# A change to a kernel

A Trainium2 kernel in raw Bass. Each change is traced through the code before it is run; then its result is given, and at the end why.

## The inputs

From the reference program:

~~~python
D_MODEL = 2048
BATCH = 1
SEQ = 256
DEPTH = 1
HEAD_DIM = 128
BRANCH_W = D_MODEL // 2
N_BRANCH = 3
NSA_HEADS = BRANCH_W // HEAD_DIM
NSA_KV_HEADS = NSA_HEADS // 4
NSA_GROUP = NSA_HEADS // NSA_KV_HEADS
CMP_BLOCK = 32
CMP_STRIDE = 16
SEL_BLOCK = 64
SEL_TOPK = 16
WINDOW = 512
Q_BLOCK = 128
SEL_QCHUNK = 16
SB_HEADS = BRANCH_W // HEAD_DIM
HG_DK = 128
HG_DV = 128
HG_HEADS = BRANCH_W // HG_DV
HG_CHUNK = 64
D_FF = 256 * ((8 * D_MODEL // 3 + 255) // 256)
CONV_W = 3
REL_BUCKETS = 32
REL_MAX_DIST = 128
EPS = 1e-6
NEG = -1e30
TINY = 1e-30
NSA_Q = NSA_HEADS * HEAD_DIM
NSA_KV = NSA_KV_HEADS * HEAD_DIM
NSA_GATE = 3 * NSA_HEADS
SB_W = SB_HEADS * HEAD_DIM
HG_KW = HG_HEADS * HG_DK
HG_VW = HG_HEADS * HG_DV
SPLIT_SIZES = (NSA_Q,) + (NSA_KV,) * 6 + (NSA_GATE,) + (SB_W,) * 3 + (HG_KW, HG_KW, HG_VW, HG_VW, N_BRANCH * D_MODEL)
IN_COLS = sum(SPLIT_SIZES)
N_HEADS = 4
BRANCH_WIDTH = N_HEADS * HEAD_DIM
N_BRANCHES = 4
DIFF_DIM = HEAD_DIM // 2
IDX_HEADS = 16
def setup_inputs(seed=0):
    out = dict(first_inputs(seed))
    for name, value in second_inputs(seed + 1).items():
        if name != "x":
            out[name + "_2"] = value
    return out
def setup_inputs(seed=0):
    import zlib
    import numpy as np
    out = dict(_drawn_inputs(seed))
    spreads = {}
    factors = {'norm_attn': 3.96,
     'nsa_q_gain': 8.0,
     'nsa_k_gain': 8.0,
     'cmp_pos': 8.0,
     'rel_bias': 7.347,
     'hg_norm_gain': 8.0,
     'norm_ffn': 4.158,
     'conv_b': 4.206,
     'diff_lq1_2': 64.0,
     'diff_lk1_2': 6.183,
     'diff_lq2_2': 42.048,
     'diff_lk2_2': 31.096,
     'diff_subln_w_2': 42.788,
     'norm_w_2': 3.713,
     'fox_b_f_2': 8.0}
    for name, (base, spread) in spreads.items():
        noise = np.random.default_rng([zlib.crc32(name.encode()), seed]).standard_normal(out[name].shape)
        drawn = base * np.exp(spread * noise) if base else spread * noise
        out[name] = jnp.asarray(drawn.astype(out[name].dtype))
    for name, factor in factors.items():
        out[name] = (out[name] * factor).astype(out[name].dtype)
    return out
~~~

## The kernel

This version passes the check below. Parts that the changes do not touch are left out, as marked.

~~~python
from contextlib import ExitStack
import math
import concourse.bass as bass
import numpy as np
from concourse import mybir
F32 = mybir.dt.float32
F32R = mybir.dt.float32r
I32 = mybir.dt.int32
ALU = mybir.AluOpType
ACT = mybir.ActivationFunctionType
AX = mybir.AxisListType.X
T = 256
P = 128
D = 2048
KT = D // P
# ... lines 16 to 30 left out
SEG = 384
# ... lines 32 to 105 left out
C_EPS = 0
C_ID = C_EPS + 1
C_NEG1, C_LE, C_SBM = (C_ID + i * P for i in range(1, 4))
C_HGM = C_SBM + SEG
C_GT = C_HGM + 7 * P
C_ROW = C_GT + P
N_CONST = C_ROW + 1
# ... lines 113 to 125 left out
def build(nc, wstream, xT_d, const_d, vec_d, tab_d, hot_d, out):
    bias_d = nc.dram_tensor("bias_scratch", (N_BROW, P, PITCH), F32, kind="Internal").ap()
    row_d = nc.dram_tensor("row_scratch", (N_BROW, SEG), F32, kind="Internal").ap()
    x1_d = nc.dram_tensor("x1_scratch", (P, KT, T), F32, kind="Internal").ap()
    x2_d = nc.dram_tensor("x2_scratch", (P, KT, T), F32, kind="Internal").ap()
    gate_d = nc.dram_tensor("gate_scratch", (6, 4, 2, P, 512), F32, kind="Internal").ap()
    with ExitStack() as ctx:
        base = (nc.sbuf_base + 63) // 64 * 64
        TILE = T * 4
# ... lines 135 to 140 left out
        top = [o_small]
        def at(name, shape, offset, dt=F32):
            return nc.alloc_sbuf_tensor_at(name, shape, dt, offset=offset)
        def small(name, cols, dt=F32):
            t = at(name, [P, cols], top[0], dt)
            top[0] += (cols * 4 + 31) // 32 * 32
# ... lines 147 to 154 left out
        SCR = at("scratch", [P, KT * T], o_ar + 76 * TILE)
        XT = at("XT", [P, KT, T], o_ar + 76 * TILE)
        GL = at("GL", [P, KT * T], o_hl)
        XV = [[at(f"XV{i}{j}", [P, 8, P], o_ar + a * TILE, F32R) for j, a in enumerate(two)] for i, two in enumerate(((8, 72), (12, 16)))]
# ... lines 159 to 164 left out
        SCRR = at("scratch_r", [P, KT * T], o_ar + 76 * TILE, F32R)
# ... lines 166 to 177 left out
        XG = [XT, A[:, 72:88, :], GL[:, :].rearrange("p (k t) -> p k t", t=T), XT2]
        U_STEP = (16, 32, 36)
        UX = [at(f"UX{i}", [P, KT + d, T], o_ar + a * TILE, F32R) for i, (a, d) in enumerate(zip((40, 24, 8), U_STEP))]
        UH = [u[:, 0:KT, :] for u in UX]
        UL = [u[:, d:d + KT, :] for u, d in zip(UX, U_STEP)]
# ... lines 183 to 189 stand in the diff
        tab = small("tab", N_BROW)
        btile = [small(f"btile{i}", SEG) for i in range(2)]
        rstd = small("rstd", T)
        o_gates = top[0]
# ... lines 194 to 197 left out
        sc = small("sc", 32)
        st = small("st", 32)
# ... lines 200 to 205 left out
        top8 = small("top8", 16)
        lam = small("lam", 16)
        gring = [[SCR[:, 3072 + t * 512:3584 + t * 512] for t in range(2)], [A[:, 56:58, :].rearrange("p a t -> p (a t)"), at("gates_vc", [P, 2 * T], o_gates)[:, :]]]
        assert top[0] <= nc.sbuf_usable_end, (top[0], nc.sbuf_usable_end)
        sqsum, sqt = gates, vc
        def C(c, n=P):
            return cst[:, c:c + n]
        ones, ident = ones_r[:, :].bitcast(F32), C(C_ID)
        gps = [ctx.enter_context(nc.psum_tensor(f"gemm{i}", [P, 512], F32)) for i in range(2)]
        M = ctx.enter_context(nc.psum_tensor("mix", [P, 6, 512], F32))
        OUT_AT = (0, 2, 4, 8, 12, KT)
        def token_half(h):
            return slice(h * P, h * P + P)
        sums = [M[:, b, 0:T] for b in (5, 5, 0, 5)]
        def early_bank(r, j):
# ... lines 221 to 241 left out
        def gate_blocks(g):
            k = (g - B_G) // 4
            first = B_G + 16 * (k // 4) + 8 * (k % 4 // 2) + k % 2
            return slice(first, first + 8, 2) if B_G <= g < B_Y else slice(g, g + 4)
# ... lines 246 to 269 left out
 att_s att_logit att_max att_exp att_p att_pt att_ptc att_o att_out
 head_sq sum_hi head_ss head_ln head_rstd""".split()
# ... lines 272 to 280 left out
        class Step:
            def __init__(self, eng, sem):
                self.eng, self.sem, self.n, self.it, self.per = eng, sem, 0, 0, 0
            def mark(self, ins):
                ins.then_inc(self.sem, 1)
                self.n += 1
                return ins
            def hold(self):
                self.eng.wait_ge(self.sem, self.n + self.it * self.per)
            def link(self, ins):
                self.mark(ins)
                self.hold()
# ... lines 293 to 311 left out
        def fourth(k):
            return slice(k * 512, k * 512 + 512)
# ... lines 314 to 336 left out
        LAST = slice(KT - 4, KT)
# ... lines 338 to 368 left out
            o = (V_ATTN, V_FFN, V_N2, V_FIN)[r]
            return vec[:, o + c:o + c + 1] if isinstance(c, int) else vec[:, bass.ds(c + o, 1)]
        def sb_buf(h):
            o = (h % 2) * 4 * SEG
            return [SCR[:, o + i * SEG:o + (i + 1) * SEG] for i in range(4)]
# ... lines 374 to 379 stand in the diff
        @block.sync
        def _(sp):
            def load(n, slot):
                g = group_of(n) if isinstance(n, int) else None
                if g is None:
# ... lines 385 to 393 left out
            def reload(n, slot, turn, i, j):
# ... lines 395 to 425 left out
            sp.dma_start(cst[:, C_ID:], const_d[:, C_ID:]).then_inc(s["const_in"], 16)
# ... lines 427 to 450 left out
            for h in range(2):
                for k, (a, b) in enumerate(zip(OUT_AT, OUT_AT[1:])):
# ... lines 453 to 457 left out
        def _(pool):
# ... lines 459 to 482 left out
            def quarter(k):
                return slice(4 * k, 4 * k + 4)
# ... lines 485 to 514 left out
            for half, done in enumerate((8, 16)):
                pool.wait_ge(s["xd_done"], done)
                h = slice(8 * half, 8 * half + 8)
# ... lines 518 to 543 left out
        def _(pe):
            def mm3(ps, w, mh, ml, slot, first, last, **kw):
                pe.matmul(ps, whi[slot][:, w], mh, start=first, stop=False, **kw)
                pe.matmul(ps, whi[slot][:, w], ml, start=False, stop=False, **kw)
                return pe.matmul(ps, wlo[slot][:, w], mh, start=False, stop=last, **kw)
# ... lines 549 to 558 left out
            def cols(t):
                return slice(t * P, (t + 1) * P)
# ... lines 561 to 575 left out
            def project(n0, count, mh, ml, fresh=None):
                u0 = use(n0)
                def body(n, slot, turn, i, j):
# ... lines 579 to 618 left out
            def unit_block(ps, n, k0, total, xh, xl):
# ... lines 620 to 622 left out
                for t in range(2):
                    bank = ps[t].rearrange("p (c f) -> p c f", c=4)
# ... lines 625 to 630 left out
            def merged_turn(sem, done, free, mg, u, banks):
# ... lines 632 to 634 left out
                for t in range(2):
                    for c in range(4):
                        o, to = u * 1024 + t * 512 + c * P, (c % 2) * T + t * P
                        ins = turn(banks[c // 2][:, to:to + P], mg[:, o:o + P])
# ... lines 639 to 655 left out
            def pair(n0, sem, marks, mh, mx, between=None, after=None):
                u0 = use(n0)
                pe.wait_ge(s["evac_done"], u0 - 1)
                for part, (count, ks) in enumerate(marks):
                    pe.wait_ge(sem, count)
                    for b in range(2):
                        if part == 0:
# ... lines 663 to 665 left out
                        if part == len(marks) - 1:
# ... lines 667 to 669 left out
                        if after and after[0] == (part, b):
# ... lines 671 to 688 left out
            def norm_sums(r):
                bank = sums[r]
                if r != 0:
                    pe.wait_ge(s["acc_ready"], r)
                    ins = pe.matmul(bank, ones, sqsum[:, :], start=True, stop=r != 2)
                if r in (0, 2):
                    pe.wait_ge(s["ones_in"], 1)
                    pe.wait_ge(s["sq_sum"], 5 if r == 0 else 8)
                    ins = pe.matmul(bank, ones, SQ[r][:, 0, :], start=r == 0, stop=True)
# ... lines 698 to 708 left out
                    ins = group(early_bank(r, j), range(KT), KT, cols, lambda k: UH[r][:, k, :], lambda k: ux(r, k), n % RING)
                    ins.then_inc(s["gemm_done"], 1)
            def sum_parts(bank, hi, lo):
                pe.matmul(bank, ones_r[:, :], hi, start=True, stop=False)
# ... lines 713 to 718 stand in the diff
            def piece(n, q):
                pe.wait_ge(*piece_done("lo", n, q))
                if n:
                    ins = group(early_bank(0, n), range(4 * q, 4 * q + 4), KT, cols, lambda k: UH[0][:, k, :], lambda k: ux(0, k), n)
# ... lines 723 to 732 left out
            for h in range(2):
                pe.wait_ge(*half_done("lo", h))
# ... lines 735 to 754 left out
            for b in range(6):
                c = slice(b * 512, (b + 1) * 512)
                ins = sum_parts(M[:, b, :], nsa_hi[:, c], SCRR[:, c])
# ... lines 758 to 780 left out
            for j in range(2):
                ins = turn(M[:, 5, j * 30:j * 30 + 30], SCR[0:30, 768 + j * P:768 + (j + 1) * P], 30)
# ... lines 783 to 792 left out
            advance(1)
            pe.wait_ge(s["head_sq"], 2)
            pe.matmul(M[:, 0, 0:30], ones, gl[:, 0:30], start=True, stop=True).then_inc(s["head_ss"], 1)
            advance(1)
            pe.wait_ge(s["cmp_ready"], 1)
# ... lines 798 to 804 stand in the diff
                pe.matmul(M[:, 0, 0:T + 16], q1, KB[:, g, :], start=True, stop=True)
                pe.matmul(M[:, 0, T + 16:SEG + 32], q0, KB[:, g, 0:P + 16], start=True, stop=True)
                pe.matmul(M[:, 1, 0:T], q1, A[:, 16 + g, :], start=True, stop=True)
                pe.matmul(M[:, 1, T:SEG], q0, A[:, 16 + g, 0:P], start=True, stop=True).then_inc(s["att_s"], 1)
            nsa_scores(0)
            for h in range(HEADS):
                g = h // 4
# ... lines 812 to 821 stand in the diff
                    nsa_scores(h + 1)
                advance(1)
                pe.wait_ge(s["att_ptc"], h + 1)
                if h:
                    pe.wait_ge(s["att_out"], h)
# ... lines 827 to 841 left out
            for h in range(HEADS):
# ... lines 843 to 847 left out
                for part in sb_parts(h):
                    pe.matmul(M[:, b, 0:SEG], negge[:, :], part, start=False, stop=False, skip_group_check=True)
                pe.matmul(M[:, b, P:T], C(C_NEG1), lm[:, T:SEG], start=False, stop=True,
# ... lines 851 to 862 left out
            for lv in range(8):
                if lv == 0:
# ... lines 865 to 868 left out
                    for b in range(4):
                        c = slice(b * 512, (b + 1) * 512)
                        ins = sum_parts(M[:, 2 + b, :], diag_hi[:, c], SCRR[:, c])
# ... lines 872 to 877 left out
                for h in range(HEADS):
                    w = slice(h * P, h * P + P)
# ... lines 880 to 887 left out
            for h in range(HEADS):
                o, w = M[:, h // 2, (h % 2) * T:(h % 2) * T + T], slice(h * P, h * P + P)
# ... lines 890 to 895 left out
            for b in range(4):
                c = slice(b * 512, (b + 1) * 512)
# ... lines 898 to 969 left out
            for t in range(2):
                ins = turn(M[:, 4, t * 32:t * 32 + 20], A[64:84, 56, t * P:t * P + P], 20, 64)
# ... lines 972 to 974 left out
            pe.matmul(M[:, 5, 0:2], ones, lam[:, 0:2], start=True, stop=True).then_inc(s["fox_mm"], 1)
# ... lines 976 to 978 left out
            le = C(C_LE)
            ls = lsf[:, 24:32]
            pe.matmul(M[:, 4, 0:4], le, ls[:, 0:4], start=True, stop=True)
            pe.matmul(M[:, 4, 4:8], ones, ls[:, 0:4], start=True, stop=False)
# ... lines 983 to 986 left out
            for h in range(HEADS2):
# ... lines 988 to 990 left out
                pe.matmul(o[:, P:T], l0, ones, start=True, stop=False)
# ... lines 992 to 995 left out
            for h in range(IDX_HEADS):
                r = slice(64 * (h % 2), 64 * (h % 2) + 64)
# ... lines 998 to 1006 left out
            def scores(i):
                kind, h = i // HEADS2, i % HEADS2
                b0 = (0, 36, 24, 12)[kind]
                for c in range(2 if kind == 2 else 1):
                    r = slice(64 * c, 64 * c + 64) if kind == 2 else slice(0, P)
# ... lines 1012 to 1015 left out
            scores(0)
            advance(TOPK_STEPS)
            for i in range(4 * HEADS2):
                kind, h = i // HEADS2, i % HEADS2
# ... lines 1020 to 1029 stand in the diff
                if i == 3 * HEADS2:
                    pe.wait_ge(s["head_sq"], 4)
                    for b in range(2):
                        c = slice(b * 512, (b + 1) * 512)
                        ins = sum_parts(M[:, 4 + b, :], diff_hi[:, c], SCRR[:, c])
# ... lines 1035 to 1070 left out
            def turn_last(t):
                pe.wait_ge(s["fin_copy"], t + 1)
                for c in range(4):
                    ins = turn(gps[t][:, c * P:c * P + P], last_tok[t][:, c * P:c * P + P])
# ... lines 1075 to 1083 left out
            for c in range(4):
                pe.matmul(M[:, 1, c * P:c * P + P], XT2[:, KT - 4 + c, token_half(1)], ident, start=c == 0, stop=False, is_transpose=True)
# ... lines 1086 to 1091 left out
            pe.matmul(M[:, 2, 0:P], ones, sqt[:, token_half(0)], start=True, stop=True).then_inc(s["ss_ready"], 1)
# ... lines 1093 to 1097 left out
            pe.matmul(M[:, 5, 0:1], sqsum[:, token_half(1)], ones[:, 0:1], start=True, stop=True).then_inc(s["ss_ready"], 1)
            pe.wait_ge(s["rstd_ready"], 5)
            pe.matmul(M[:, 3, 0:P], rstd[:, P:P + 1].to_broadcast([P, P]), ident, start=True, stop=True).then_inc(s["fin_row"], 1)
            turn_last(1)
        @block.scalar
        def _(act):
            me = Step(act, s["act_step"])
            f = act.activation
            def split(n, slot, turn):
                if isinstance(n, int) and group_of(n) == B_V0:
                    act.wait_ge(v0_sem(slot), 32)
                act.wait_ge(raw_in[slot], (turn + 1) * 16)
                f(whi[slot][:, :], raw[slot][:, :], ACT.Copy).then_inc(s["hi_ready"], 1)
            def ahead(n, slot, turn):
# ... lines 1112 to 1114 left out
                if isinstance(n, int) and n + AHEAD == N_BLOCKS - 1:
                    hi, full = whi[s2 % RING], raw[s2 % RING]
                    act.wait_ge(half_in, 48)
                    f(last_half(hi[:, :], 0), last_half(full[:, :], 0), ACT.Copy).then_inc(s["hi_piece"], 1)
                    act.wait_ge(raw_in[s2 % RING], (turn + s2 // RING + 1) * 16)
                    f(last_half(hi[:, :], 1), last_half(full[:, :], 1), ACT.Copy).then_inc(s["hi_ready"], 1)
                    return
                split(n + AHEAD, s2 % RING, turn + s2 // RING)
            def plain(n0, count, take=None):
                def body(n, slot, turn, i, j):
                    ahead(n, slot, turn)
                    if take:
                        take(n, (use(n0) + j) % 2, i, j, turn - (n0 + j) // RING)
# ... lines 1128 to 1150 left out
            def high(r, k):
                act.wait_ge(s["hp_ready"], 4 * r + k + 1)
                c = slice(4 * k, 4 * k + 4)
# ... lines 1154 to 1171 left out
            def high_piece(n, q):
                act.wait_ge(piece_sem(n, q), 16)
                f(whi[n][:, fourth(q)], raw[n][:, fourth(q)], ACT.Copy).then_inc(piece_done("hi", n, q)[0], 1)
# ... lines 1175 to 1191 left out
            for h in range(2):
                act.wait_ge(raw_in[3] if h else half_in, 16)
                c = slice(1024 * h, 1024 * h + 1024)
                f(whi[3][:, c], raw[3][:, c], ACT.Copy).then_inc(half_done("hi", h)[0], 1)
# ... lines 1196 to 1246 left out
            SE = SCR[:, 0:768]
# ... lines 1248 to 1251 left out
            def nsa_exps(h):
                act.wait_ge(s["att_max"], h + 1)
                seg = [SE[:, 0:T], SE[:, SEG:SEG + T], SE[:, T:SEG], SE[:, SEG + T:768], sc[:, 0:15], sc[:, 16:23]]
# ... lines 1255 to 1258 left out
            for h in range(HEADS):
                advance(2)
                act.wait_ge(s["att_pt"], h + 1)
# ... lines 1262 to 1402 left out
            def hi(pair, b):
# ... lines 1404 to 1474 left out
            for i in range(4 * HEADS2):
                b0 = (0, 36, 24, 12)[i // HEADS2]
                advance(2)
                act.wait_ge(s["att_pt"], HEADS + i + 1)
# ... lines 1479 to 1533 left out
        def _(dve):
            me = Step(dve, s["dve_step"])
            tt, ts, stt = dve.tensor_tensor, dve.tensor_scalar, dve.scalar_tensor_tensor
            def split(n, slot, turn):
                dve.wait_ge(s["hi_ready"], n + 1)
                if isinstance(n, int) and n == N_NSA - 1:
                    w = whi[slot][:, :].rearrange("p (k c) -> p k c", c=P)
                    r = raw[slot][:, :].rearrange("p (k c) -> p k c", c=P)
                    tt(w[:, :, 32:56], r[:, :, 0:24], w[:, :, 0:24].bitcast(F32), ALU.subtract).then_inc(s["lo_ready"], 1)
                    return
                tt(wlo[slot][:, :], raw[slot][:, :], whi[slot][:, :].bitcast(F32), ALU.subtract).then_inc(s["lo_ready"], 1)
            def ahead(n, slot, turn):
# ... lines 1546 to 1548 left out
                if isinstance(n, int) and n + AHEAD == N_BLOCKS - 1:
                    for h in range(2):
                        hi, lo, full = (last_half(v[s2 % RING][:, :], h) for v in (whi, wlo, raw))
                        dve.wait_ge(s["hi_ready"] if h else s["hi_piece"], N_BLOCKS if h else 11)
                        tt(lo, full, hi.bitcast(F32), ALU.subtract).then_inc(s["lo_ready"] if h else s["lo_piece"], 1)
# ... lines 1554 to 1645 left out
            def fold(d, a, done):
                tt(d[:, 0:a, :], d[:, 0:a, :], d[:, a:2 * a, :], ALU.add).then_inc(s["sq_sum"], 1)
                if a > 1:
                    dve.wait_ge(s["sq_sum"], done)
            def normed(r, k, sem):
                c = slice(4 * k, 4 * k + 4)
                if r == 0:
                    for i in range(4 * k, 4 * k + 4):
                        ins = stt(NM[0][:, i, :], XT[:, i, :], gain(0, i), rstd[:, :], ALU.mult, ALU.mult)
# ... lines 1655 to 1657 left out
            def low(r, k):
                dve.wait_ge(s["hh_ready"], 4 * r + k + 1)
                c = slice(4 * k, 4 * k + 4)
                tt(HL[:, c, :], NM[r][:, c, :], HH[:, c, :].bitcast(F32), ALU.subtract).then_inc(s["h_ready"], 1)
            def early_low(r, count, c):
                dve.wait_ge(s["xg_h"], count)
                tt(pick_tiles(UL[r], c), pick_tiles(XG[r], c), pick_tiles(UH[r], c).bitcast(F32), ALU.subtract).then_inc(s["xg_l"], 1)
            def pick_tiles(view, c):
                return view[:, c, :] if isinstance(c, slice) else pick_tile(view, c)
            def early(r, n0, take):
                if r:
                    ahead(n0, n0 % RING, n0 // RING)
                if r == 2:
                    dve.wait_ge(s["sq_ready"], 6)
                    for i, a in enumerate((4, 2, 1)):
# ... lines 1673 to 1692 left out
            def square_up(r, x, i):
                me.hold()
                me.link(tt(sqsum[:, :], sqsum[:, :], sqt[:, :], ALU.add))
                me.mark(tt(sqt[:, :], x, x, ALU.mult))
                if isinstance(i, int) and i == KT - 1:
                    summed(r)
                ins = ts(pick_tile(XG[r], i), x, gain(r, i), None, ALU.mult)
                if r == 1 or r == 2 and i % 4 == 3:
                    ins.then_inc(s["xg_ready"], 1)
            def no_squares():
                dve.memset(sqt[:, :], 0.0)
                me.mark(dve.memset(sqsum[:, :], 0.0))
            def summed(r):
                me.hold()
                tt(sqsum[:, :], sqsum[:, :], sqt[:, :], ALU.add).then_inc(s["acc_ready"], 1)
            def rest(dst, src, hi, n):
                dve.wait_ge(s["sum_hi"], n)
                return tt(dst, src, hi.bitcast(F32), ALU.subtract)
# ... lines 1711 to 1713 left out
            dve.memset(ones, 1.0)
            dve.memset(cst[:, C_EPS:C_EPS + 1], EPS).then_inc(s["ones_in"], 1)
            dve.wait_ge(s["gains_in"], 16)
            def low_piece(n, q):
                dve.wait_ge(*piece_done("hi", n, q))
                c = fourth(q)
                tt(wlo[n][:, c], raw[n][:, c], whi[n][:, c].bitcast(F32), ALU.subtract).then_inc(piece_done("lo", n, q)[0], 1)
            def x_low(i):
                dve.wait_ge(*x_done("xg_h", "x_high", i))
                stt(UL[0][:, i, :], XT[:, i, :], gain(0, i), UH[0][:, i, :].bitcast(F32), ALU.mult, ALU.subtract
# ... lines 1724 to 1735 left out
            for h in range(2):
                dve.wait_ge(*half_done("hi", h))
                c = slice(1024 * h, 1024 * h + 1024)
                tt(wlo[3][:, c], raw[3][:, c], whi[3][:, c].bitcast(F32), ALU.subtract).then_inc(half_done("lo", h)[0], 1)
            def add_squares(k):
# ... lines 1741 to 1743 left out
                tt(SQ[0][:, 0:4, :], SQ[0][:, 0:4, :], SQ[0][:, 4 * k:4 * k + 4, :], ALU.add).then_inc(s["sq_sum"], 1)
# ... lines 1745 to 1754 left out
            at[0] = EARLY[0]
            advance(B_V0 + 3 - EARLY[0])
            values(0, 3)(at[0], None, 0, 0)
            ahead(at[0], at[0] % RING, at[0] // RING)
# ... lines 1759 to 1764 stand in the diff
            advance(1)
            tt(SCR[:, 0:2048], tiles(0, 8), tiles(0, 8), ALU.mult)
            tt(SCR[:, 2048:2560], tiles(12, 14), tiles(12, 14), ALU.mult)
            me.mark(tt(SCR[:, 2560:3072], tiles(16, 18), tiles(16, 18), ALU.mult))
            advance(1)
            me.hold()
            rest(SCRR[:, 0:3072], SCR[:, 0:3072], nsa_hi[:, :], 1).then_inc(s["head_sq"], 1)
            advance(1)
            for j in range(2):
                src = tiles(8 + 2 * j, 10 + 2 * j).rearrange("p (g t) -> p g t", g=KV)
                dst = blkF[:, j, :, 0:30].rearrange("p l (g n) -> p l g n", g=KV)
                for g in range(KV):
                    for lh in range(2):
                        view = src[:, g, 16 * lh:16 * lh + 16 * N_CMP].rearrange("p (n l) -> p l n", l=16)
                        pos = vec[:, V_POS + j * CMP_L + 16 * lh:V_POS + j * CMP_L + 16 * lh + 16]
                        ins = tt(dst[:, 16 * lh:16 * lh + 16, g, :], view, pos.unsqueeze(2).to_broadcast([P, 16, N_CMP]), ALU.add)
                ins.then_inc(s["blk_f"], 1)
            advance(1)
            for j in range(2):
                dve.wait_ge(s["blk_h"], j + 1)
                tt(blkX[:, j, :, 32:64], blkF[:, j, :, :], blkX[:, j, :, 0:32].bitcast(F32), ALU.subtract).then_inc(s["blk_l"], 1)
            advance(3)
            dve.wait_ge(s["head_rstd"], 1)
            for a, b, g in ((0, 8, V_QG), (12, 14, V_KG + 1), (16, 18, V_KG + 2)):
# ... lines 1789 to 1792 left out
                ins = stt(d, x, vec[:, g:g + 1], r, ALU.mult, ALU.mult)
# ... lines 1794 to 1801 left out
            me.link(tt(x, x, M[0:30, 0, 0:T], ALU.add))
            me.link(tt(x2, x, x, ALU.mult))
            me.link(ts(x2, x2, 0.044715, 1.0, ALU.mult, ALU.add))
# ... lines 1805 to 1813 left out
            for c, (t, k) in enumerate(((1, 1), (1, 2), (0, 1), (0, 2), (1, 0), (0, 0))):
                if c == 5:
                    ins = ts(g6[:, :, c], gv[:, t, :, k], cst[:, C_ROW:C_ROW + 1], None, ALU.mult)
# ... lines 1817 to 1820 left out
            me.mark(dve.memset(sc[:, :], 0.0))
# ... lines 1822 to 1824 left out
            stt(KB[:, :, 0:15], pair[0], vec[:, V_KG:V_KG + 1], pair[1], ALU.mult, ALU.mult).then_inc(s["cmp_ready"], 1)
            me.hold()
            advance(1)
            SE = SCR[:, 0:768]
            def nsa_logits(h):
# ... lines 1830 to 1832 left out
                stt(SE[:, 0:T], M[:, 0, 16:T + 16], SCALE, bt[:, 0:T], ALU.mult, ALU.add)
                stt(SE[:, T:SEG], M[:, 0, T + 32:SEG + 32], SCALE, bt[:, T:SEG], ALU.mult, ALU.add)
                stt(SE[:, SEG:768], M[:, 1, 0:SEG], SCALE, bt[:, :], ALU.mult, ALU.add)
                stt(sc[:, 0:15], M[:, 0, 0:15], SCALE, bt[:, 31:T:16], ALU.mult, ALU.add)
                stt(sc[:, 16:23], M[:, 0, T + 16:T + 23], SCALE, bt[:, T + 31:SEG:16], ALU.mult, ALU.add).then_inc(s["att_logit"], 1)
                dve.wait_ge(s["att_logit"], h + 1)
                se = SE.rearrange("p (b c) -> p b c", b=2)
                max_rows(st[:, 16:18], se[:, :, 0:T])
                max_rows(st[:, 18:20], se[:, :, T:SEG])
                max_rows(st[:, 20:21], sc[:, 0:15])
                me.link(max_rows(st[:, 21:22], sc[:, 16:23]))
                ts(st[:, 0:6], st[:, 16:22], -1.0, None, ALU.mult).then_inc(s["att_max"], 1)
            nsa_logits(0)
            for h in range(HEADS):
                dve.wait_ge(s["att_exp"], h + 1)
                if at[0] == V_GROUPS[2] + 3:
# ... lines 1849 to 1857 stand in the diff
                    nsa_logits(h + 1)
                advance(1)
            dve.wait_ge(s["evac_done"], use(B_HG))
            ts(tiles(20, 28), tiles(20, 28), SCALE, None, ALU.mult).then_inc(s["sb_q"], 1)
            def logs(h):
                ln, rz, lm = sb_buf(h)[0:3]
                dve.wait_ge(s["sb_lg"], h + 1)
                hi, lo = sb_parts(h)
                me.link(tt(lm, rz, ln, ALU.add))
                tt(hi, lm, cst[:, C_SBM:C_SBM + SEG], ALU.mult)
                me.link(tt(lm, lm, cst[:, C_SBM:C_SBM + SEG], ALU.mult))
                tt(lo, lm, hi.bitcast(F32), ALU.subtract).then_inc(s["sb_lm"], 1)
# ... lines 1870 to 1872 left out
            for h in range(HEADS):
                aa = sb_buf(h)[3]
                dve.wait_ge(s["sb_a"], h + 1)
                stt(aa, aa, 3e38, cst[:, C_SBM:C_SBM + SEG], ALU.min, ALU.mult).then_inc(s["sb_am"], 1)
                if h + 1 < HEADS:
                    logs(h + 1)
                if h in (4, 6):
                    t = h // 2 - 2
                    dve.wait_ge(s["gemm_done"], B_HG + 24)
                    me.mark(dve.tensor_copy(by_head(HQ[:, t * HALF:(t + 1) * HALF]), heads_of(tiles(44, 52), t)))
# ... lines 1883 to 1885 left out
            for t in range(2):
                ins = stt(by_head(HF[:, t * HALF:(t + 1) * HALF]), heads_of(tiles(52, 60), t), 0.0, heads_of(SCR[:, 0:2048], t),
                          ALU.min, ALU.subtract)
            me.link(ins)
            def to_seam(lv):
                m = 1 << lv
                if lv == 7:
                    ends = by_head(HF[:, 0:HALF])[:, :, P - 1:P].to_broadcast([P, HEADS, P])
                    ins = tt(by_head(KS), ends, by_head(HF[:, 0:HALF]), ALU.subtract)
                else:
                    ins = tt(ks(m), seams(m), firsts(HF, m), ALU.subtract)
# ... lines 1897 to 1899 left out
            for lv in range(8):
# ... lines 1901 to 1907 left out
                if lv == 7:
                    mask = C(C_GT).bitcast(I32).unsqueeze(1).to_broadcast([P, HEADS, P])
                    me.link(dve.copy_predicated(by_head(AA1), mask, by_head(AA0)))
                    tt(by_head(AA0), by_head(AA0), C(C_LE).unsqueeze(1).to_broadcast([P, HEADS, P]), ALU.mult).then_inc(s["hg_a"], 1)
# ... lines 1912 to 1919 left out
                else:
                    tt(ks(m), ks(m), firsts(HK, m), ALU.mult)
                    tt(qs(m), qs(m), seconds(HQ, m), ALU.mult).then_inc(s["hg_x2"], 1)
                    me.link(tt(seconds(HF, m), seconds(HF, m), seams(m), ALU.add))
                if lv == 0:
                    advance(1)
                    rest(SCRR[:, 0:2048], SCR[:, 0:2048], diag_hi[:, :], 2).then_inc(s["hg_kl"], 1)
                advance(HG_STEP - 1)
                if lv == 0:
                    dve.wait_ge(s["hg_d"], 1)
                    for aa, b in ((AA0, 2), (AA1, 4)):
                        ins = tt(by_head(aa), by_head(M[:, b:b + 2, :].rearrange("p a b -> p (a b)")),
                                 ident.unsqueeze(1).to_broadcast([P, HEADS, P]), ALU.mult)
# ... lines 1933 to 1939 left out
            me.link(stt(tiles(44, 52), tiles(44, 52), vec[:, V_HG:V_HG + 1], tiles(36, 44), ALU.mult, ALU.mult))
            tt(tiles(44, 52), tiles(44, 52), tiles(68, 76), ALU.mult).then_inc(s["hg_out"], 1)
            dve.wait_ge(s["hg_out"], 1)
            def operand(n):
                o = (0, 20, 44)[n]
                dve.wait_ge(s["o_h"], n + 1)
                tt(OL[n % 2][:, :, :], A[:, o:o + 8, :], OH[n % 2][:, :, :].bitcast(F32), ALU.subtract).then_inc(s["o_l"], 1)
            def product(y, out, total, unit, first, gate, mg, tmp):
                tt(mg if first else tmp, y, gate, ALU.mult).then_inc(out, 1)
                if not first:
                    dve.wait_ge(out, unit + 1)
                    tt(mg, mg, tmp, ALU.add).then_inc(total, 1)
            def gated1(b, u):
                unit, c = N_U * b + u, slice(u * 1024, (u + 1) * 1024)
# ... lines 1954 to 1958 left out
            def unit_low(u):
                dve.wait_ge(s["mg_h"], u + 1)
                tt(unit_tiles(HL, u), M[:, 4:6, :].rearrange("p b (a t) -> p (b a) t", a=2), unit_tiles(HH, u).bitcast(F32), ALU.subtract
                   ).then_inc(s["mg_l"], 1)
            def residual(r, x):
                def take(n, u0, i, j):
# ... lines 1965 to 1967 left out
                    me.link(tt(d, d, bank[:, T:2 * T], ALU.add))
                    tt(d, d, bank[:, 0:T], ALU.add).then_inc(s["evac_done"], 1)
# ... lines 1970 to 1991 left out
            def take_split(n, slot, turn, i, j):
                take(n, use(B_O), i, j)
                ahead(n, slot, turn)
# ... lines 1995 to 2003 left out
            def taps(u, i, j, pair):
# ... lines 2005 to 2009 left out
                me.link(stt(c[:, 1:T], product[:, 0:T - 1], col(1), c[:, 1:T], ALU.mult, ALU.add))
                stt(c[:, 2:T], product[:, 0:T - 2], col(0), c[:, 2:T], ALU.mult, ALU.add).then_inc(s["f_taps"], 1)
# ... lines 2012 to 2020 left out
            def ffn_low(pair, b):
# ... lines 2022 to 2024 left out
                tt(l, cbuf[:, b, 0, :], h.bitcast(F32), ALU.subtract).then_inc(s["f_lo"], 1)
# ... lines 2026 to 2039 left out
            def down_tile(half, c):
# ... lines 2041 to 2045 left out
                me.link(tt(d, d, bank[:, T:2 * T], ALU.add))
                tt(d, d, bank[:, 0:T], ALU.add).then_inc(s["xd_done"], 1)
# ... lines 2048 to 2062 left out
            early_low(2, 4 + KT + 1, slice(0, 4))
            early_low(2, 4 + KT + 2, slice(4, 8))
            plain(B_DN + N_DN // 2 + 14, N_DN // 2 - 16)
            def with_gains2(k):
                dve.wait_ge(s["xd_done"], 4 * k + 4)
                for i in range(4 * k, 4 * k + 4):
                    ins = ts(XG[2][:, i, :], XR[:, i, :], gain(2, i), None, ALU.mult)
# ... lines 2070 to 2078 left out
            early_low(2, 4 + KT + 3, slice(8, 12))
            early_low(2, 4 + KT + 4, slice(12, 16))
# ... lines 2081 to 2089 left out
            tt(lsf[:, 0:8].rearrange("p (t h) -> p t h", t=2), tmv[:, :, 16:20],
               vec[:, V_BF:V_BF + 4].unsqueeze(1).to_broadcast([P, 2, 4]), ALU.add).then_inc(s["fs_ln"], 1)
            advance(1)
            dve.wait_ge(s["lam_e"], 1)
            me.link(tt(lam[:, 8:9], lam[:, 5:6], lam[:, 4:5], ALU.subtract))
            lambda_init = 0.8 - 0.6 * math.exp(0.0)
            me.link(ts(lam[:, 9:10], lam[:, 8:9], -lambda_init, None, ALU.add))
            dve.wait_ge(s["fs_ln"], 2)
            ls = lsf[:, 24:32]
            stt(ls, lsf[:, 0:8], 0.0, lsf[:, 16:24], ALU.min, ALU.subtract).then_inc(s["fs_ls"], 1)
            dve.wait_ge(s["fs_ls"], 1)
            ts(SCR[:, 0:1024].rearrange("p (a b) -> p a b", b=P), ls.unsqueeze(2).to_broadcast([P, 8, P]),
# ... lines 2102 to 2110 left out
            for h in range(HEADS2):
                o = M[:, h // 2, (h % 2) * T:(h % 2) * T + T]
                fb = foxb(h)
                stt(fb[:, 0:T], o, lsf[:, 36 + h:37 + h], mask[:, 0:T], ALU.add, ALU.add).then_inc(s["fs_bias"], 1)
                stt(fb[:, T:SEG], o[:, 0:P], lsf[:, 32 + h:33 + h], mask[:, T:SEG], ALU.add, ALU.add).then_inc(s["fs_bias"], 1)
            advance(1)
            acc = SCR[:, 768:768 + SEG]
            for h in range(IDX_HEADS):
# ... lines 2119 to 2125 left out
                stt(acc[:, 0:T], r[:, 0:T], w1, prev[:, 0:T], ALU.mult, ALU.add)
                stt(acc[:, T:SEG], r[:, T:SEG], w0, prev[:, T:SEG], ALU.mult, ALU.add).then_inc(s["ix_acc"], 1)
# ... lines 2128 to 2130 left out
            for r in range(TOPK // 8):
                for t, w in enumerate((slice(0, T), slice(T, SEG))):
                    ins = dve.max(top8[:, 8 * t:8 * t + 8], acc[:, w])
                me.link(ins)
                for t, w in enumerate((slice(0, T), slice(T, SEG))):
# ... lines 2136 to 2139 left out
            me.link(ts(acc, acc, -2e38, NEG, ALU.is_gt, ALU.mult))
            def stretch(i):
                kind = i // HEADS2
                n = 2 if kind == 2 else 1
                return kind, n, SCR[:, 2048:2048 + n * SEG]
            def logits(i):
                kind, n, E = stretch(i)
                dve.wait_ge(s["att_s"], HEADS + i + 1)
                if kind < 3:
# ... lines 2149 to 2153 left out
                for c in range(n):
                    ins = stt(E[:, c * SEG:(c + 1) * SEG], M[:, c, 0:SEG], SCALE if kind != 2 else 64.0 ** -0.5, bt[:, :], ALU.mult, ALU.add)
                ins.then_inc(s["att_logit"], 1)
                dve.wait_ge(s["att_logit"], HEADS + i + 1)
                if kind == 0:
                    me.link(tt(E, E, acc, ALU.add))
                e2 = E.rearrange("p (b c) -> p b c", b=n)
                smax = st[:, 16:20].rearrange("p (c t) -> p c t", t=2)
                max_rows(smax[:, 0:n, 0], e2[:, :, 0:T])
                me.link(max_rows(smax[:, 0:n, 1], e2[:, :, T:SEG]))
                ts(st[:, 0:2 * n], st[:, 16:16 + 2 * n], -1.0, None, ALU.mult).then_inc(s["att_max"], 1)
            def silu(b):
                dve.wait_ge(s["z_sig"], b + 1)
                me.mark(tt(z_tiles(b), z_tiles(b), z_gate(b), ALU.mult))
            def gated_out(b, heads):
                me.hold()
                dve.wait_ge(s["att_out"], HEADS + heads)
                tt(z_tiles(b), z_tiles(b), tiles(12 * b, 12 * b + 4), ALU.mult).then_inc(s["y_f"], 1)
            def y_low(b):
                dve.wait_ge(s["y_h"], Y_ORDER.index(b) + 1)
                w = slice(4 * b, 4 * b + 4)
                tt(YL[:, w, :], A[:, 58 + 4 * b:62 + 4 * b, :], YH[:, w, :].bitcast(F32), ALU.subtract).then_inc(s["y_l"], 1)
            logits(0)
            for i in range(4 * HEADS2):
                kind, n, E = stretch(i)
                dve.wait_ge(s["att_exp"], HEADS + i + 1)
# ... lines 2180 to 2191 stand in the diff
                    rest(SCRR[:, 0:1024], SCR[:, 0:1024], diff_hi[:, :], 4).then_inc(s["head_sq"], 1)
                if i + 1 < 4 * HEADS2:
                    logits(i + 1)
                advance(1)
                if i in (HEADS2, HEADS2 + 1):
# ... lines 2197 to 2206 left out
                if i in (3 * HEADS2 + 1, 3 * HEADS2 + 2):
                    b = i - 3 * HEADS2 - 1
                    dve.wait_ge(s["head_rstd"], 4)
                    me.mark(dve.reciprocal(SCR[:, b * 512:b * 512 + 512], SCR[:, b * 512:b * 512 + 512]))
            me.hold()
            me.link(stt(tiles(24, 28), tiles(24, 28), vec[:, V_SUB:V_SUB + 1], SCR[:, 0:1024], ALU.mult, ALU.mult))
            me.link(ts(tiles(24, 28), tiles(24, 28), 1.0 - lambda_init, None, ALU.mult))
# ... lines 2214 to 2220 left out
            def gated(i):
                n, c = i // N_Y2, slice((i % N_Y2) * 1024, (i % N_Y2 + 1) * 1024)
# ... lines 2223 to 2230 left out
            def turned_low(q):
                dve.wait_ge(s["mg_h"], N_U + q + 1)
                for c, bank in enumerate(turn_banks(q)):
                    k = 4 * q + 2 * c
                    ins = tt(HL[:, k:k + 2, :], bank.rearrange("p (a t) -> p a t", a=2), HH[:, k:k + 2, :].bitcast(F32), ALU.subtract)
# ... lines 2236 to 2250 left out
            me.link(tt(d, d, gps[0][:, :].rearrange("p (c t) -> p c t", c=4), ALU.add))
            me.link(tt(last_sq.rearrange("p (c t) -> p c t", c=4), d, d, ALU.mult))
            me.link(tt(last_sq[:, 0:T], last_sq[:, 0:T], last_sq[:, T:2 * T], ALU.add))
            me.link(tt(sqt[:, w], last_sq[:, 0:P], last_sq[:, P:T], ALU.add))
            dve.wait_ge(s["acc_ready"], 3)
            tt(sqt[:, w], sqt[:, w], sqsum[:, w], ALU.add).then_inc(s["fin_sq"], 1)
            me.mark(tt(d, d, four, ALU.mult))
            dve.wait_ge(s["ln_ready"], 4)
            dve.reciprocal(rstd[:, 0:P], rstd[:, 0:P]).then_inc(s["rstd_ready"], 1)
            me.hold()
# ... lines 2261 to 2266 left out
            ts(rstd[:, P + 2:P + 3], M[:, 5, 0:1], 1.0 / D, EPS, ALU.mult, ALU.add).then_inc(s["fin_sq"], 1)
# ... lines 2268 to 2279 left out
def _constants():
    c = np.zeros((P, N_CONST), np.float32)
    i = np.arange(P)
    r, q = i[:, None], i[None, :]
    c[:, C_ID:C_ID + P] = r == q
# ... lines 2285 to 2371 left out
    ins = {"wstream": stream, "xT": np.ascontiguousarray(a["x"][0].reshape(T, KT, P).transpose(2, 1, 0)),
           "consts": const, "vecs": vec, "tables": tab, "onehot": hot}
# ... lines 2374 to 2379 left out
~~~

## The check

Each version is built for the chip and then run in the instruction-level simulator with its race detector on. The run must end, and the outputs must be finite and agree with the reference within bounds. A version can fail by a data race, a semaphore race, a deadlock, NaN or inf, wrong values, a read of memory that it has not written, or a refusal by the build. The simulator fills memory that was never written with NaN and refuses most reads of bytes that still belong to an earlier tile. The race detector takes semaphore waits and drains, with what follows from them, as order. Queue order serves between TensorE's matmuls and transposes, except in the row-tile case below; on another engine it does not order a compute instruction's write after an earlier compute instruction's read, whatever the distance. It also counts as data races, when nothing orders them, two engines on one PSUM bank and 32-partition quadrant, reads included; two matmuls from different row tiles of one tiling mode into one bank and quadrant; and two Pool instructions in which different Q7 cores both read or both write the same 16 partitions, the cores being counted from each operand's start partition. A wait on an engine's compute instruction covers its earlier compute instructions. Most reads of SBUF or PSUM bytes last written under another tensor's name are refused, padding included.

## Change 1, to the kernel above

~~~diff
--- before.py
+++ after.py
@@ -183,7 +183,9 @@
         NM = [XG[0], XG[1], A[:, 60:76, :], A[:, 40:56, :]]
         SQ = [A[:, 24:40, :], None, A[:, 24:32, :]]
         KB = A[:, 68:71, :].rearrange("p a t -> p (a t)")[:, 0:2 * (T + 16)].rearrange("p (g k) -> p g k", g=KV)
+        o_cst = top[0]
         cst = small("cst", N_CONST)
+        ident_r = at("cst_r", [P, N_CONST], o_cst, F32R)[:, C_ID:C_ID + P]
         vec = small("vec", N_VEC)
         negge = small("negge", P, F32R)
         ones_r = small("ones_r", P, F32R)
@@ -374,6 +376,8 @@
         def sb_parts(h):
             o = (h % 2) * 4 * SEG
             return SCRR[:, o:o + SEG], SCRR[:, o + SEG:o + 2 * SEG]
+        E_HI = 2304
+        E2_HI = (2816, 3840)
         MG1, tmp1 = tiles(52, 68), (tiles(68, 72), tiles(72, 76))
         MG2, tmp2 = tiles(16, 32), (tiles(32, 36), tiles(36, 40))
         block = ctx.enter_context(nc.Block())
@@ -713,6 +717,9 @@
                 return pe.matmul(bank, ones_r[:, :], lo, start=False, stop=True)
             def turn(ps, src, n=P, p0=0):
                 return pe.transpose(ps, src, ident[p0:p0 + n, p0:p0 + n])
+            def turn_parts(ps, hi, lo):
+                pe.matmul(ps, hi, ident_r, start=True, stop=False)
+                return pe.matmul(ps, lo, ident_r, start=False, stop=True)
             pe.wait_ge(s["warm_zero"], 1)
             for i in range(N_WARM):
                 pe.matmul(M[:, 5, 0:T], A[:, 20, 0:P], A[:, 20, :], start=True, stop=True)
@@ -798,7 +805,6 @@
             pe.wait_ge(s["gate_ready"], 1)
             pe.wait_ge(s["nsa_qk"], 1)
             PT, PC = SCR[:, 1024:1024 + 768], SCR[:, 2048:2048 + T]
-            SE = SCR[:, 0:768]
             def nsa_scores(h):
                 g = h // 4
                 q0, q1 = A[:, h, 0:P], A[:, h, P:T]
@@ -812,10 +818,10 @@
                 advance(2)
                 pe.wait_ge(s["att_p"], h + 1)
                 for b in range(2):
-                    e = SE[:, b * SEG:(b + 1) * SEG]
-                    turn(M[:, 4 + b, 0:P], e[:, T:SEG])
-                    turn(M[:, 4 + b, P:T], e[:, 0:P])
-                    turn(M[:, 4 + b, T:SEG], e[:, P:T])
+                    hi, lo = (SCRR[:, o + b * SEG:o + (b + 1) * SEG] for o in (E_HI, 0))
+                    turn_parts(M[:, 4 + b, 0:P], hi[:, T:SEG], lo[:, T:SEG])
+                    turn_parts(M[:, 4 + b, P:T], hi[:, 0:P], lo[:, 0:P])
+                    turn_parts(M[:, 4 + b, T:SEG], hi[:, P:T], lo[:, P:T])
                 turn(M[0:N_CMP, 4, SEG:512], sc[:, 16:31])
                 turn(M[0:N_CMP, 5, SEG:512], sc[:, 0:15]).then_inc(s["att_pt"], 1)
                 if h + 1 < HEADS:
@@ -1020,10 +1026,11 @@
                 b0 = (0, 36, 24, 12)[kind]
                 advance(2)
                 pe.wait_ge(s["att_p"], HEADS + i + 1)
-                e = SCR[:, 2048:2048 + SEG]
-                turn(M[:, 2, 0:P], e[:, T:SEG])
-                turn(M[:, 2, P:T], e[:, 0:P])
-                turn(M[:, 2, T:SEG], e[:, P:T]).then_inc(s["att_pt"], 1)
+                lo = SCRR[:, 2048:2048 + SEG]
+                hi1, hi0 = SCRR[:, E2_HI[0]:E2_HI[0] + T], SCRR[:, E2_HI[1]:E2_HI[1] + P]
+                turn_parts(M[:, 2, 0:P], hi0, lo[:, T:SEG])
+                turn_parts(M[:, 2, P:T], hi1[:, 0:P], lo[:, 0:P])
+                turn_parts(M[:, 2, T:SEG], hi1[:, P:T], lo[:, P:T]).then_inc(s["att_pt"], 1)
                 if i + 1 < 4 * HEADS2:
                     scores(i + 1)
                 advance(1)
@@ -1759,6 +1766,7 @@
             at[0] += 1
             advance(1)
             dve.wait_ge(s["const_in"], 32)
+            me.link(dve.tensor_copy(ident_r, ident))
             stt(negge[:, :], C(C_LE), -1.0, ident, ALU.add, ALU.subtract)
             tt(sel[:, :], ident[:, 0:24], ident[:, 32:56], ALU.add)
             dve.memset(blkF[:, :, :, 30:32], 0.0)
@@ -1849,9 +1857,15 @@
                     value_half(2, 0)
                 me.link(dve.reciprocal(st[:, 16:22], st[:, 8:14]))
                 me.link(tt(st[:, 24:30], st[:, 16:22], gate6[:, h * 6:h * 6 + 6], ALU.mult))
-                seg = [SE[:, 0:T], SE[:, SEG:SEG + T], SE[:, T:SEG], SE[:, SEG + T:768], sc[:, 0:15], sc[:, 16:23]]
-                for i, e in enumerate(seg):
-                    ins = ts(e, e, st[:, 24 + i:25 + i], None, ALU.mult)
+                part = [slice(0, T), slice(SEG, SEG + T), slice(T, SEG), slice(SEG + T, 768)]
+                for i, w in enumerate(part):
+                    ins = ts(SCRR[:, E_HI:E_HI + 768][:, w], SE[:, w], st[:, 24 + i:25 + i], None, ALU.mult)
+                me.mark(ins)
+                for i, e in enumerate((sc[:, 0:15], sc[:, 16:23])):
+                    ts(e, e, st[:, 28 + i:29 + i], None, ALU.mult)
+                me.hold()
+                for i, w in enumerate(part):
+                    ins = stt(SCRR[:, w], SE[:, w], st[:, 24 + i:25 + i], SCR[:, E_HI:E_HI + 768][:, w], ALU.mult, ALU.subtract)
                 ins.then_inc(s["att_p"], 1)
                 advance(2)
                 if h + 1 < HEADS:
@@ -2180,12 +2194,16 @@
                 me.link(dve.reciprocal(st[:, 16:16 + 2 * n], st[:, 8:8 + 2 * n]))
                 if kind == 2:
                     me.link(ts(st[:, 18:20], st[:, 18:20], lam[:, 9:10], None, ALU.mult))
-                for t, w in enumerate((slice(0, T), slice(T, SEG))):
-                    ins = ts(E[:, w], E[:, w], st[:, 16 + t:17 + t], None, ALU.mult)
-                if kind == 2:
-                    me.link(ins)
-                    for t, (a, b) in enumerate(((0, T), (T, SEG))):
-                        ins = stt(E[:, a:b], E[:, SEG + a:SEG + b], st[:, 18 + t:19 + t], E[:, a:b], ALU.mult, ALU.add)
+                for t, (a, b) in enumerate(((0, T), (T, SEG))):
+                    w, hi = slice(a, b), E2_HI[t]
+                    if kind == 2:
+                        me.link(ts(E[:, w], E[:, w], st[:, 16 + t:17 + t], None, ALU.mult))
+                        me.link(stt(E[:, w], E[:, SEG + a:SEG + b], st[:, 18 + t:19 + t], E[:, w], ALU.mult, ALU.add))
+                        me.link(dve.tensor_copy(SCRR[:, hi:hi + b - a], E[:, w]))
+                        ins = tt(SCRR[:, 2048 + a:2048 + b], E[:, w], SCR[:, hi:hi + b - a], ALU.subtract)
+                    else:
+                        me.link(ts(SCRR[:, hi:hi + b - a], E[:, w], st[:, 16 + t:17 + t], None, ALU.mult))
+                        ins = stt(SCRR[:, 2048 + a:2048 + b], E[:, w], st[:, 16 + t:17 + t], SCR[:, hi:hi + b - a], ALU.mult, ALU.subtract)
                 ins.then_inc(s["att_p"], 1)
                 advance(2)
                 if i == 3 * HEADS2:
~~~

### Trace

1. The hunks, in order.
 - Allocation: `o_cst = top[0]` is taken before `cst`. A new F32R tensor named `cst_r` is placed at `o_cst` and sliced to `ident_r`, the 128 columns from `C_ID`.
 - Constants: `E_HI = 2304` and `E2_HI = (2816, 3840)` are columns of scratch.
 - PE helper: `turn_parts` is two F32R matmuls into one PSUM block, start then stop.
 - PE branch 1: the removed `SE`; the transposes into banks 4 and 5 become `turn_parts` on SCRR, hi at 2304, lo at 0.
 - PE branch 2: bank 2, lo at 2048, hi at 2816 and 3840.
 - DVE start: `me.link(dve.tensor_copy(ident_r, ident))`.
 - DVE branch 1: hi written to SCRR 2304:3072, lo to SCRR 0:768, then `att_p`.
 - DVE branch 2: hi and lo per token half, with kind 2 combined first.

2. Space. `at("cst_r", ..., o_cst, F32R)` names an existing range, so `top[0]` moves only through `small("cst", N_CONST)`, as before. No growth. The view is [P, N_CONST] of 4-byte elements, so column `C_ID` = 1 sits on the same byte as in `cst`. The alias holds the identity bytes exactly.

3. The copy `dve.tensor_copy(ident_r, ident)`. The source is `cst[:, C_ID:C_ID+128]`, loaded by `sp.dma_start(cst[:, C_ID:], ...)`, with `dve.wait_ge(s["const_in"], 32)` just above. Source and destination are the same addresses, element for element. Question: can a 2-port mode read already overwritten data? The Trainium skill's Vector engine page warns about partial overlap, where a shifted source loses part of the second half. Here the shift is zero and 0 and 1 are exact in any rounding, so the values survive. `me.link` marks and then holds, so DVE goes on only after the write has landed.

4. Names. After step 3 the bytes of columns 1 to 128 were last written under `cst_r`. Who reads them next, and under what name? The very next instruction is `stt(negge[:, :], C(C_LE), -1.0, ident, ALU.add, ALU.subtract)`. `ident` comes from `ones, ident = ones_r[:, :].bitcast(F32), C(C_ID)`, and `C` returns `cst[:, c:c + n]`. That is a read under `cst` of bytes last written under `cst_r`. The check states that most such reads are refused. Does any line rewrite `cst` in between? Between the copy and `stt` there is only the hold. The printed load of `cst[:, C_ID:]` was awaited before the copy. The refusal stands.

5. Is the rule perhaps loose about views of one range? The printed code separates two cases. Where one tensor is read with another dtype, it uses a bitcast of the written tensor: `whi[slot][:, :].bitcast(F32)`, `UH[0][:, i, :].bitcast(F32)`, `tt(lo, lm, hi.bitcast(F32), ALU.subtract)`, and `ones` as a bitcast of `ones_r`. Where scratch changes from SCR to SCRR, as in `rest(SCRR[:, 0:3072], SCR[:, 0:3072], ...)`, the writer uses SCRR and the PE's `sum_parts(M[:, b, :], nsa_hi[:, c], SCRR[:, c])` reads SCRR. No printed line of the kernel before the change reads under one name what another name wrote. The case in step 4 is different: a separate tensor, not a bitcast.

6. Other readers of `ident` would meet the same refusal: `tt(sel[:, :], ident[:, 0:24], ident[:, 32:56], ALU.add)` just after, every PE `turn`, and the diagonal mask `ident.unsqueeze(1)`. They come later than `stt`.

7. Branch 1 on DVE, h = 0. SE at SCR 0:768 is written by `nsa_logits(0)` under SCR, and ACT exponentiates that view. First loop: `ts(SCRR[:, E_HI:E_HI + 768][:, w], SE[:, w], ...)` for four ranges covering 2304:3072, written as SCRR. `me.mark(ins)`, two `sc` scalings, `me.hold()`. The mark covers the earlier writes, so the read-after-write is ordered. Then `stt(SCRR[:, w], SE[:, w], ..., SCR[:, E_HI:E_HI + 768][:, w], ...)` reads 2304:3072 under SCR, though SCRR wrote it one loop earlier. This is a second refusal of the same kind, with no bitcast.

8. Branch 1 ordering for h = 1 to 7. PE reads hi and lo for head h, then issues `nsa_scores(h + 1)` with `att_s`. DVE's `nsa_logits(h + 1)` rewrites 0:768 after the wait on `att_s`, whose deciding lines are left out. If it waits for h + 2, the increment lies behind the PE reads of head h, and matmuls complete in program order. E_HI for h + 1 is written later still. No race shows. PC is 2048:2304 and PT 1024:1792, so 2304:3072 is disjoint from both, and `gring` starts at 3072.

9. PSUM groups. In bank 4 + b each block is start then stop before the next block starts. The skill's PSUM page says a starting matmul clears bits over the bank and leaves the data, so finished blocks keep their values. The closing `turn` into columns SEG:512 is likewise after them. For `hi` as stationary, the result is hi.T times the identity, 128 by 128, and the sum of the two parts is the transposed probability. The layout is right.

10. Branch 2, kind 0, t = 0: hi goes to SCRR 2816:3072 from E 2048:2304, linked, then lo goes to SCRR 2048:2304, reading `SCR[:, hi:hi + b - a]`. That is again an SCR read of SCRR bytes. t = 1: hi at 3840:3968, lo at 2304:2432. For kind 2, E spans 2048:2816, so hi at 2816 does not touch it. Columns 3840:3968 lie inside `gring[0][1]` (3584:4096). Whether that half of the ring is live in this phase stands in left-out lines, so nothing is concluded from it.

11. Order of `att_p` in branch 2: t = 0 writes precede the increment on the last subtraction, and a wait on a compute instruction covers its engine's earlier compute instructions. PE reads hi0 as 128 columns at 3840 and hi1 as 256 at 2816, which matches the writes.

12. Weighing. The first fault met is the read of `ident` by `stt(negge...)` right after the copy into `ident_r`. It follows on every schedule, early in the run and before any attention. The two SCR reads of SCRR bytes come later, with the same kind of refusal. The possible ring overlap is only possible, not shown. The arithmetic and ordering otherwise look sound. The forecast is a refused read of bytes belonging to another tensor.

Verdict before the run: it reads memory that it has not written, or goes out of bounds (chance of passing: 10 in 100).

### Result

The version read memory that it had not written, or went out of bounds.

~~~text
RuntimeError: Attempt to read data for sbuf tensor cst_88 (id: 45) accessed memory that's potentially conflicting with
  - cst_r_89 (line 143, 
~~~

## Trying a fix

Step 4 found it: `cst_88` (id 45) is the tensor read, and `cst_r_89`, allocated at line 143 inside `at`, owns the bytes. The message is cut after that line number. Steps 7 and 10 name the same slip in scratch; all readers need the writer's name through a bitcast.

~~~diff
--- before.py
+++ after.py
@@ -213,5 +213,5 @@
         def C(c, n=P):
             return cst[:, c:c + n]
-        ones, ident = ones_r[:, :].bitcast(F32), C(C_ID)
+        ones, ident = ones_r[:, :].bitcast(F32), ident_r.bitcast(F32)
         gps = [ctx.enter_context(nc.psum_tensor(f"gemm{i}", [P, 512], F32)) for i in range(2)]
         M = ctx.enter_context(nc.psum_tensor("mix", [P, 6, 512], F32))
@@ -1767,5 +1767,5 @@
             advance(1)
             dve.wait_ge(s["const_in"], 32)
-            me.link(dve.tensor_copy(ident_r, ident))
+            me.link(dve.tensor_copy(ident_r, C(C_ID)))
             stt(negge[:, :], C(C_LE), -1.0, ident, ALU.add, ALU.subtract)
             tt(sel[:, :], ident[:, 0:24], ident[:, 32:56], ALU.add)
@@ -1866,5 +1866,5 @@
                 me.hold()
                 for i, w in enumerate(part):
-                    ins = stt(SCRR[:, w], SE[:, w], st[:, 24 + i:25 + i], SCR[:, E_HI:E_HI + 768][:, w], ALU.mult, ALU.subtract)
+                    ins = stt(SCRR[:, w], SE[:, w], st[:, 24 + i:25 + i], SCRR[:, E_HI:E_HI + 768][:, w].bitcast(F32), ALU.mult, ALU.subtract)
                 ins.then_inc(s["att_p"], 1)
                 advance(2)
@@ -2201,8 +2201,8 @@
                         me.link(stt(E[:, w], E[:, SEG + a:SEG + b], st[:, 18 + t:19 + t], E[:, w], ALU.mult, ALU.add))
                         me.link(dve.tensor_copy(SCRR[:, hi:hi + b - a], E[:, w]))
-                        ins = tt(SCRR[:, 2048 + a:2048 + b], E[:, w], SCR[:, hi:hi + b - a], ALU.subtract)
+                        ins = tt(SCRR[:, 2048 + a:2048 + b], E[:, w], SCRR[:, hi:hi + b - a].bitcast(F32), ALU.subtract)
                     else:
                         me.link(ts(SCRR[:, hi:hi + b - a], E[:, w], st[:, 16 + t:17 + t], None, ALU.mult))
-                        ins = stt(SCRR[:, 2048 + a:2048 + b], E[:, w], st[:, 16 + t:17 + t], SCR[:, hi:hi + b - a], ALU.mult, ALU.subtract)
+                        ins = stt(SCRR[:, 2048 + a:2048 + b], E[:, w], st[:, 16 + t:17 + t], SCRR[:, hi:hi + b - a].bitcast(F32), ALU.mult, ALU.subtract)
                 ins.then_inc(s["att_p"], 1)
                 advance(2)
~~~

Only the copy still reads the identity under `cst`, where the DMA wrote it; every later use of `ident` carries the name `cst_r`. The three subtractions read the high parts under `scratch_r`. No space or count changes. A left-out use of `ident` before the copy would now read unwritten bytes, though the printed transposes follow it. The other risk is a left-out user of scratch columns 2816:3072 or 3840:3968. A pass is more likely than not. Chance of passing: 79 in 100.

The patched version passed the check.

The run confirms the rename as a whole: the build, the race detector and the values pass. The program writes and reads the same bytes in the same order, so the patch only quiets the name rule; it was not run on a chip. It gives nothing up. The three rewritten scratch reads, in two hunks, were not tested alone. The try's "would now read unwritten bytes" fits only a use of `ident` before the load: between the load and the copy the bytes are written, but under `cst`, and the name rule would refuse the read. That "the printed transposes follow it" rests on left-out waits.

## Why change 1 failed

The check states the deciding rule: most reads of SBUF or PSUM bytes last written under another tensor's name are refused. Before the change, `cst` was the only printed name over the constants, so `ident` as `C(C_ID)` read what the load wrote. The reading instruction is not named; likely it is `stt(negge[:, :], C(C_LE), -1.0, ident, ALU.add, ALU.subtract)`, next on the queue.

Addresses, values and order stay the same, so the repair satisfies a name rule rather than correcting data: by the code the copy puts each 0 or 1 back on its own address, and `me.link` holds DVE until it is done. On a chip: not run.

The trace in hindsight. Steps 3 and 4 decided it, and both hold on this point: the copy leaves columns 1 to 128 under `cst_r`, and `ident` reads them under `cst`. Step 3's "a shifted source loses part of the second half" is wrong: by the Trainium skill's Vector engine page, the elements that came out wrong are the last ones of the destination's first half; with a shift of zero nothing rests on it. Step 6's "They come later than `stt`" holds for `sel` and the diagonal mask, on the same queue, but for the PE turns it rests on waits that are left out. Step 8's "If it waits for h + 2" leaves the order open, since that wait is not printed. Step 10 left open columns 3840:3968 inside `gring[0][1]`, 3584:4096; the patched version keeps those columns and that order, so under this check both doubts are settled. Step 12's "The two SCR reads of SCRR bytes" counts one too few: the change has three, one in branch 1 and two in branch 2, where step 10 passed over the `tt` of kind 2. None of the three was reached before the first run stopped, and the patched version rewrote all of them in the same try.

To carry over. When a change lays a second tensor over existing bytes and writes through it, check that every later reader, old aliases such as `ident` included, goes through the written tensor or a bitcast of it, until the bytes are written again under the reader's own name.
